# A change to a kernel

A Trainium2 kernel in Tile. Each change is traced through the code before it is run; then its result is given, and at the end why.

## The inputs

From the reference program:

~~~python
D_MODEL = 2048
BATCH = 1
SEQ = 256
DEPTH = 1
HEAD_DIM = 128
ATTN_GROUPS = ((128, 1), (512, 4), (2048, 16))
N_GROUPS = 3
ATTN_HEADS_PER_GROUP = 8
ATTN_QKV_WIDTH = N_GROUPS * ATTN_HEADS_PER_GROUP * HEAD_DIM
ATTN_OUT_WIDTH = ATTN_HEADS_PER_GROUP * HEAD_DIM
HGRN_HEADS = 8
HGRN_KEY_DIM = 128
HGRN_VAL_DIM = 128
HGRN_WIDTH = HGRN_HEADS * HGRN_KEY_DIM
HGRN_CHUNK = 64
ROPE_THETA = 10000.0
NORM_EPS = 1e-6
D_FF = -(-8 * D_MODEL // (3 * 256)) * 256
IN_COLS = 3 * ATTN_QKV_WIDTH + 4 * HGRN_WIDTH + 2 * D_MODEL
kernel_name = "hybrid_dilated_attn_hgrn2_gated_block"
_drawn_inputs = setup_inputs
def setup_inputs(seed: int = 0) -> dict:
    key = jax.random.key(seed)
    ks = jax.random.split(key, 16)
    f32 = jnp.float32
    def w(k, shape, fan_in):
        return jax.random.normal(k, shape, f32) * (fan_in ** -0.5)
    def gain(k, shape):
        return 1.0 + 0.02 * jax.random.normal(k, shape, f32)
    return {
        "x": jax.random.normal(ks[0], (BATCH, SEQ, D_MODEL), f32),
        "w_in": w(ks[1], (DEPTH, D_MODEL, IN_COLS), D_MODEL),
        "w_attn_branch": w(ks[2], (DEPTH, ATTN_OUT_WIDTH, D_MODEL), ATTN_OUT_WIDTH),
        "w_hgrn_branch": w(ks[3], (DEPTH, HGRN_HEADS * HGRN_VAL_DIM, D_MODEL), HGRN_HEADS * HGRN_VAL_DIM),
        "w_mix_out": w(ks[4], (DEPTH, D_MODEL, D_MODEL), D_MODEL),
        "hgrn_lower_bounds": 0.1 * jax.random.normal(ks[5], (DEPTH + 1, HGRN_WIDTH), f32),
        "hgrn_norm_gain": gain(ks[6], (DEPTH, HGRN_HEADS * HGRN_VAL_DIM)),
        "norm_mix_pre": gain(ks[7], (DEPTH, D_MODEL)),
        "norm_mix_post": gain(ks[8], (DEPTH, D_MODEL)),
        "w_ffn_gate_up": w(ks[9], (DEPTH, D_MODEL, 2 * D_FF), D_MODEL),
        "w_ffn_down": w(ks[10], (DEPTH, D_FF, D_MODEL), D_FF),
        "norm_ffn_pre": gain(ks[11], (DEPTH, D_MODEL)),
        "norm_ffn_post": gain(ks[12], (DEPTH, D_MODEL)),
    }
def setup_inputs(seed=0):
    import zlib
    import numpy as np
    out = dict(_drawn_inputs(seed))
    spreads = {}
    factors = {'hgrn_lower_bounds': 5.505,
     'hgrn_norm_gain': 3.56,
     'norm_mix_post': 3.467,
     'norm_ffn_pre': 3.494,
     'norm_ffn_post': 5.042}
    for name, (base, spread) in spreads.items():
        noise = np.random.default_rng([zlib.crc32(name.encode()), seed]).standard_normal(out[name].shape)
        drawn = base * np.exp(spread * noise) if base else spread * noise
        out[name] = __import__('jax').numpy.asarray(drawn.astype(out[name].dtype))
    for name, factor in factors.items():
        out[name] = (out[name] * factor).astype(out[name].dtype)
    return out
~~~

## The kernel

This version passes the check below. Parts that the changes do not touch are left out, as marked.

~~~python
from collections import deque
from contextlib import ExitStack
from itertools import product
import numpy as np
import concourse.bacc as bacc
import concourse.bass as bass
import concourse.tile as tile
from concourse import mybir
from concourse._compat import with_exitstack
from concourse.bass_utils import run_bass_kernel_spmd
from concourse.masks import make_identity
F32 = mybir.dt.float32
F32R = mybir.dt.float32r
I32 = mybir.dt.int32
AF = mybir.ActivationFunctionType
OP = mybir.AluOpType
P = 128
S = 256
D = 2048
KD = D // P
FF = 5632
KF = FF // P
HD = 128
HW = 1024
EPS = 1e-6
QSCALE = HD ** -0.5
LEVELS = (1, 2, 4, 8, 16, 32)
COL_Q, COL_K, COL_V = 0, 3072, 6144
COL_QR, COL_FR, COL_IR, COL_GR = 9216, 10240, 11264, 12288
COL_GA, COL_GB = 13312, 15360
H7 = (0, 1, 2)
PLAIN = [(m, 0) for m in range(KD // 2)]
GATE_UP = [(3, 0), (4, 0), (0, 1), (5, 0), (1, 1), (6, 0), (2, 1), (7, 0)]
MIX = [
# ... lines 35 to 38 left out
PLACE = (0, 2, 1, 3)
DOWN = [[(m, m in by7) for m in range(KF // 2)] for by7 in (range(4, 20, 3), range(3, 19, 3))]
N_F, N_RAW, N_SPLIT, AHEAD, WARM, BRIDGE = 15, 3, 3, 2, 8, 6
class Block:
    def __init__(self, kind, w, nk, col, xs, evac, pre=None, mid=None, post=None):
        self.kind, self.w, self.nk, self.col = kind, w, nk, col
        self.xs, self.evac = xs, evac
        self.pre, self.mid, self.post = pre, mid, post
        self.per = 4 if kind == "W" else 2
        self.width = 1024 // self.per
        self.steps = nk // self.per
        self.banks = None
class Wide:
    def __init__(self, w, cols, order, xs, seven, evac, flip, prep=None, pre=None, mid=None,
                 turn=None, halves=False):
        self.w, self.cols, self.order, self.xs, self.seven = w, cols, order, xs, seven
        self.evac, self.flip, self.prep, self.pre, self.mid = evac, flip, prep, pre, mid
        self.turn, self.halves, self.post = turn, halves, None
        self.last7 = max((i for i, (m, s) in enumerate(order) if s), default=None)
        self.bank, self.open, self.rest = {}, set(), None
class Joined:
    def __init__(self, first, second):
        self.parts, self.n = (first, second), first.shape[-1]
    def __getitem__(self, at):
        rows, c = at
        if c.stop <= self.n:
            return self.parts[0][rows, c]
        return self.parts[1][rows, c.start - self.n : c.stop - self.n]
@with_exitstack
def tile_hybrid_block(ctx: ExitStack, tc: tile.TileContext, t, out):
    nc = tc.nc
    PSUM = bass.MemoryType.PSUM
    cpool = ctx.enter_context(tc.tile_pool(name="cpool", bufs=1, reuse_waits="tile"))
    stream = ctx.enter_context(tc.tile_pool(name="stream", bufs=1, reuse_waits="tile"))
    rpool = ctx.enter_context(tc.tile_pool(name="rpool", bufs=1, reuse_waits="tile"))
    hpool = ctx.enter_context(tc.tile_pool(name="hpool", bufs=1, reuse_waits="tile"))
    accp = ctx.enter_context(tc.tile_pool(name="accp", bufs=4, space=PSUM))
    auxp = ctx.enter_context(tc.tile_pool(name="auxp", bufs=4, space=PSUM))
    ctx.enter_context(tc.manual_schedule())
    serial = [0]
    def nm(s):
        serial[0] += 1
        return f"{s}_{serial[0]}"
    def rslot(s):
        return rpool.tile([P, 1024], F32R, tag="r", bufs=16, name=nm(s))
    def hslot(s):
        return hpool.tile([P, 2, 512], F32, tag="h", bufs=4, name=nm(s))
    def aux():
        return auxp.tile([P, 512], F32, tag="aux", name=nm("aux"))
    def acc_bank():
        return accp.tile([P, 512], F32, tag="acc", name=nm("acc"))
    def p3(s, dtype, n, bufs, tag=None):
        return wide_pool[-1].tile([P, n], dtype, tag=tag or s, bufs=bufs, name=nm(s))
    def small(s, n=8, bufs=6):
        return cpool.tile([P, n], F32, tag=f"small{n}", bufs=bufs, name=nm(s))
    def mm(ps, lhsT, rhs, start, stop):
        nc.tensor.matmul(ps, lhsT, rhs, start=start, stop=stop, skip_group_check=True)
    def rsqrt_mean(dst, ss, n, bias=None):
        w = ss.shape[-1]
        v, y, a = (small(s)[:, :w] for s in ("v", "y", "a"))
        bias = bias or (eps[:, 0:1], eps[:, 1:2])
        nc.scalar.activation(y, ss, AF.Ln, scale=1.0 / n, bias=bias[0])
        nc.scalar.activation(y, y, AF.Exp, scale=-0.5)
        nc.vector.tensor_scalar(v, ss, -0.5 / n, bias[1], op0=OP.mult, op1=OP.add)
        if w == 1:
            nc.vector.scalar_tensor_tensor(out=a, in0=y, scalar=v, in1=y, op0=OP.mult, op1=OP.mult)
        else:
            nc.vector.tensor_mul(a, y, y)
            nc.vector.tensor_mul(a, a, v)
        nc.vector.scalar_tensor_tensor(
            out=dst, in0=a, scalar=1.5, in1=y, op0=OP.add, op1=OP.mult
        )
    warm = cpool.tile([P, 512], mybir.dt.bfloat16, name="warm")
    nc.vector.memset(warm, 0.0)
    ones = cpool.tile([P, P], F32, name="ones")
    nc.gpsimd.memset(ones, 1.0)
    ident = cpool.tile([P, P], F32, name="ident")
    make_identity(nc, ident)
    eps = cpool.tile([P, 16], F32, name="eps")
    nc.gpsimd.memset(eps[:, 0:1], EPS)
    nc.gpsimd.memset(eps[:, 1:2], -0.5 * EPS)
    rowg = cpool.tile([48, P], F32, name="rowg")
    nc.scalar.dma_start(rowg[0:16], t["norm_mix_pre"][0].rearrange("(a p) -> a p", p=P))
    nc.gpsimd.dma_start(rowg[16:32], t["norm_ffn_pre"][0].rearrange("(a p) -> a p", p=P))
    nc.gpsimd.dma_start(
        rowg[32:48], t["hgrn_lower_bounds"].rearrange("l (a p) -> (l a) p", p=P)
    )
    nc.scalar.preload_act_table_set("natural_log_exp_and_others")
    colg = cpool.tile([P, 48], F32, name="colg")
    r1c = cpool.tile([P, 2], F32, name="r1c")
    rzc = cpool.tile([P, 2], F32, name="rzc")
    r2c = cpool.tile([P, 2], F32, name="r2c")
    r3c = cpool.tile([P, 2], F32, name="r3c")
    rowb = cpool.tile([P, S], F32, name="rowb")
    dram = ctx.enter_context(
        tc.tile_pool(name="dram", bufs=1, space=bass.MemoryType.DRAM, reuse_waits="tile")
    )
    ph1 = ExitStack()
    kp = ph1.enter_context(tc.tile_pool(name="kp", bufs=1, reuse_waits="tile"))
    amask = kp.tile([P, 2, 512], F32, name="amask")
    lmask = kp.tile([P, len(LEVELS), 64], F32, name="lmask")
    tabs = kp.tile([P, 4, S], F32, name="tabs")
    lb = kp.tile([P, 120], F32, name="lb")[:, :8]
    lb1 = kp.tile([P, 8], F32, name="lb1")
    ph0 = ExitStack()
    wide_pool = [ph0.enter_context(tc.tile_pool(name="p0", bufs=1, reuse_waits="tile"))]
    cs = wide_pool[0].tile([P, 2, S], F32, name="cs")
    gainr = wide_pool[0].tile([P, HW], F32, name="gainr")
    fp = []
    def fslot(s):
        return fp[0].tile([P, 1024], F32, tag="f", bufs=N_F, name=nm(s))
    def ptile(s):
        pool, n = (wide_pool[-1], 2) if wide_pool else (fp[0], 5)
        return pool.tile([P, 512], F32, tag="p", bufs=n, name=nm(s))
    def end_phase0():
        flush(evacs)
        ph0.close()
        wide_pool.pop()
        fp.append(ph1.enter_context(tc.tile_pool(name="fp", bufs=1, reuse_waits="tile")))
        attnT.append(Split("attnT", 8))
        recT.append(Split("recT", 8))
    blocks, chunks, wides, steps = [], [], [], []
    items_pre = {}
    items, slots, loaded = [], [], [0]
    def add(*args, **kw):
        b = Block(*args, **kw)
        blocks.append(b)
        for c in range(b.steps):
            j = len(chunks)
            if c % 2 == 0:
                slots.append(lambda j=j: load_pair(j))
            items.append((chunks, j, len(slots) - 1))
            chunks.append([b, c, None, None, None])
    def add_wide(w, nk, col, xs, ev, post=None):
        for i in range(2):
            add("W", w, nk, col + 256 * i, xs, both_halves(ev, i), post=post if i == 0 else None)
    def both_halves(ev, i):
        def go(banks):
            s = ptile("sum").rearrange("p (h t) -> p h t", h=2)
            for n, ps in enumerate(banks):
                nc.scalar.activation(s[:, n, :], ps[:, S:], AF.Copy)
            for n, ps in enumerate(banks):
                nc.vector.tensor_add(s[:, n, :], ps[:, :S], s[:, n, :])
            yield from ev(i, s)
        return go
    def add_wide_block(*args, **kw):
        b = Wide(*args, **kw)
        wides.append(b)
        for i in range(len(b.order)):
            n = len(steps)
            slots.append(lambda n=n: load_wide(n))
            items.append((steps, n, len(slots) - 1))
            steps.append([b, i, None, None])
    def load_upto(n):
        while loaded[0] <= min(n, len(slots) - 1):
            slots[loaded[0]]()
            loaded[0] += 1
    def raw_slot():
        return stream.tile([P, 2048], F32, tag="raw", bufs=N_RAW, name=nm("raw"))
    def load_pair(j):
        raw = raw_slot()
        for i in range(2):
            b, c = chunks[j + i][:2]
            dst = chunks[j + i][2] = raw[:, i * 1024 : (i + 1) * 1024]
            rows = b.per * P
            src = b.w[c * rows : (c + 1) * rows, b.col : b.col + b.width]
            nc.sync.dma_start(
                dst.rearrange("p (k c) -> p k c", k=b.per),
                src.rearrange("(k p) c -> p k c", p=P),
            )
    def load_wide(n, pieces=None):
# ... lines 210 to 215 left out
        raw = steps[n][2]
        for g, ks in pieces or ((0, (0, 1)), (1, (0, 1))):
            at = g * 1024 + ks[0] * 512
            src = b.w[
                (2 * m + ks[0]) * P : (2 * m + ks[-1] + 1) * P, b.cols[g] : b.cols[g] + 512
            ]
            nc.sync.dma_start(
                raw[:, at : at + 512 * len(ks)].rearrange("p (k c) -> p k c", k=len(ks)),
                src.rearrange("(k p) c -> p k c", p=P),
            )
    pre, pre_in = {}, {}
    def weight_sums(jobs):
        for n in jobs:
            x = fp[0].tile([P, 2048], F32, tag="pre", bufs=1, name=nm("pre"))
# ... lines 230 to 246 left out
            pre[n] = dram.tile([P, 2048], F32, name=nm("presum"))
            nc.scalar.dma_start(pre[n], x)
            yield
    def fetch_sums(i):
        if i < len(items) and items[i][0] is steps:
            n = items[i][1]
            if n in pre:
                pre_in[n] = [rslot("s").bitcast(F32) for _ in range(2)]
                for h in range(2):
                    nc.sync.dma_start(pre_in[n][h], pre[n][:, h * 1024 : (h + 1) * 1024])
    def ahead_of_time():
        if fp and back:
            advance(back)
    def split(i):
        if i < len(items):
            kind, n = items[i][:2]
            (split_wide if kind is steps else split_chunk)(n)
    def prepare(i):
        split(i + AHEAD)
        fetch_sums(i + AHEAD + 2)
        if i + AHEAD < len(items):
            load_upto(items[i + AHEAD][2] + N_RAW)
    def multiply(i):
        kind, n = items[i][:2]
        if kind is chunks:
            multiply_chunk(n)
            return
        b, c = steps[n][:2]
        def between():
            if b.mid:
                b.mid(c)
                prepare(i)
            advance_lanes()
        multiply_wide(n, between=between)
    def wslot():
        return stream.tile([P, 2048], F32R, tag="w", bufs=N_SPLIT, name=nm("w"))
    def split_chunk(j):
        raw, w = chunks[j][2], wslot()
        chunks[j][3:] = wh, wl = w[:, :1024], w[:, 1024:]
        nc.scalar.activation(wh, raw, AF.Copy)
        nc.vector.tensor_sub(wl, raw, wh.bitcast(F32))
    def split_first(n, at):
        b, i, raw = steps[n][:3]
        if steps[n][3] is None:
            steps[n][3] = wslot(), p3("wl", F32R, 2048, 3)
        hi, lo = steps[n][3]
        c = slice(at * 512, (at + 1) * 512)
        nc.scalar.activation(hi[:, c], raw[:, c], AF.Copy)
        nc.vector.tensor_sub(lo[:, c], raw[:, c], hi[:, c].bitcast(F32))
    def multiply_chunk(j, sides=(0, 1)):
# ... lines 297 to 300 left out
        for s in sides:
            if s == 1 and c == 0 and b.mid:
                b.mid()
            for kk in range(b.per):
                k = b.per * c + kk
                first, last = k == 0, k == b.nk - 1
                xh, xl, both = b.xs(k)
                if b.kind == "N":
                    ps = b.banks[s]
                    sh, sl = (x[:, s * P : (s + 1) * P] for x in (xh, xl))
                    mm(ps, sh, wh[:, kk, :], first, False)
                    mm(ps, sh, wl[:, kk, :], False, False)
                    mm(ps, sl, wh[:, kk, :], False, last)
                    continue
                h, l = (w[:, kk, s * P : (s + 1) * P] for w in (wh, wl))
                pair = [(b.banks[s], h, both), (b.banks[s][:, :S], l, xh)]
                for i, (ps, x, y) in enumerate(pair if k % 2 == 0 else pair[::-1]):
                    mm(ps, x, y, first and i == 0, last and i == 1)
    def split_wide(n):
        b, i, raw = steps[n][:3]
# ... lines 321 to 323 left out
        if (b, i) == spare:
            hi = p3("spare", F32R, 2048, 1, "sum")
            lo = Joined(p3("spare", F32R, 1536, 4, "d"), p3("spare", F32R, 512, 4, "d"))
            nc.scalar.activation(hi, raw, AF.Copy)
            for c in (slice(0, 1536), slice(1536, 2048)):
                nc.vector.tensor_sub(lo[:, c], raw[:, c], hi[:, c].bitcast(F32))
# ... lines 330 to 332 left out
        if not by7:
            for c in (slice(0, 1024), slice(1024, 2048)) if b.halves else (slice(0, 2048),):
                nc.scalar.activation(hi[:, c], raw[:, c], AF.Copy)
                next(prep, None)
                nc.vector.tensor_sub(lo[:, c], raw[:, c], hi[:, c].bitcast(F32))
# ... lines 338 to 340 left out
        if by7 == 2:
            for c, x in zip((slice(0, 1024), slice(1024, 2048)), pre_in.pop(n)):
                nc.scalar.activation(hi[:, c], x, AF.Copy)
                nc.vector.tensor_sub(lo[:, c], x, hi[:, c].bitcast(F32))
            dhi, dlo = p3("dh", F32R, 1536, 4, "d"), p3("dl", F32R, 1536, 4, "d")
            nc.scalar.activation(dhi, d, AF.Copy)
            nc.vector.tensor_sub(dlo, d, dhi.bitcast(F32))
            steps[n][3] = hi, lo, dhi, dlo
            return
        s = p3("sum", F32, 2048, 1)
        nc.vector.tensor_sub(
            s[:, :1024].rearrange("p (a c) -> p a c", a=2),
            raw[:, 512:1536].rearrange("p (a c) -> p a c", a=2),
            raw[:, None, :512].to_broadcast([P, 2, 512]),
        )
        nc.scalar.activation(hi[:, :1024], s[:, :1024], AF.Copy)
        nc.vector.tensor_add(s[:, 1024:1536], raw[:, 512:1024], s[:, 512:1024])
        nc.vector.tensor_sub(s[:, 1536:], raw[:, 1536:], s[:, 1024:1536])
        nc.scalar.activation(hi[:, 1024:], s[:, 1024:], AF.Copy)
        next(prep, None)
        dhi, dlo = p3("dh", F32R, 1536, 4, "d"), p3("dl", F32R, 1536, 4, "d")
        nc.scalar.activation(dhi, d, AF.Copy)
        for c in (slice(0, 1024), slice(1024, 2048)):
            nc.vector.tensor_sub(lo[:, c], s[:, c], hi[:, c].bitcast(F32))
# ... lines 365 to 367 left out
    def multiply_wide(n, sides=(0, 1), groups=(0, 1), between=lambda: None):
        b, i = steps[n][:2]
        m, by7 = b.order[i]
        def bank(key, side):
            if key not in b.bank:
                b.bank[key] = acc_bank() if b.flip != (side == 1) else aux()
            return b.bank[key]
        def prod(key, x, w, j, last=False):
            ps = bank(key, 0 if type(key) is tuple else 1)
            wh, wl = (v[:, j * 512 : (j + 1) * 512] for v in w)
            mm(ps, x[0], wh, key not in b.open, False)
            mm(ps, x[0], wl, False, False)
            mm(ps, x[1], wh, False, last)
            b.open.add(key)
        def act_of(s, k):
            return [x[:, s * P : (s + 1) * P] for x in b.xs(2 * m + k)[:2]]
# ... lines 384 to 397 left out
        t, d, sums = w[:2], w[2:], b.seven(m)
        at = PLACE if by7 == 2 else range(4)
        last = i == b.last7
        def by_raw():
            prod((0, 1), act_of(0, 1), d, 2)
            prod((0, 0), sums(3), d, 0)
            prod("p1", act_of(0, 0), d, 1, last)
        def by_sums():
            prod("p6", sums(1), t, at[2], last)
            prod("p5", sums(0), t, at[1], last)
            prod("p7", sums(2), t, at[0], last)
            prod((1, 1), act_of(1, 1), t, at[3])
        first, second = (by_raw, by_sums) if b.prep or last else (by_sums, by_raw)
        first()
        between()
        second()
    def gather(b):
        e = {k: p3("e", F32, 512, 6) for k in ((0, 1), (1, 1), (0, 0), (1, 0))}
        x = b.bank
        nc.scalar.activation(e[0, 1], x["p1"], AF.Copy)
        nc.vector.tensor_add(e[1, 1], x["p6"], e[0, 1])
        nc.vector.tensor_add(e[0, 0], x["p5"], e[1, 1])
        nc.vector.tensor_add(e[1, 0], x["p7"], e[0, 0])
        nc.vector.tensor_add(e[1, 1], x["p7"], e[1, 1])
        b.rest = e
# ... lines 423 to 435 left out
    def sums_of(dst):
        return lambda n: (dst[:, 0, n, :], dst[:, 1, n, :])
    x7, y7 = {}, {}
    def pair_sums(src, out, slot, pairs=H7):
        for m in pairs:
            f = ptile("f").rearrange("p (k t) -> p k t", k=2)
            x = src.slots[m]
            nc.vector.tensor_add(f, x[:, :, 0, :].bitcast(F32), x[:, :, 1, :].bitcast(F32))
            dst = slot().rearrange("p (z n t) -> p z n t", z=2, n=4)
            yield
            for part in seven_sums(f, dst):
                yield
                part()
            out[m] = sums_of(dst)
            yield
    class Split:
        def __init__(self, s, nk, slot=rslot):
            self.flat = [slot(s) for _ in range(nk // 2)]
            self.slots = [x.rearrange("p (k z t) -> p k z t", k=2, z=2) for x in self.flat]
            self.there = set()
        def __call__(self, k):
            x = self.slots[k // 2]
            both = self.flat[k // 2][:, k % 2 * 512 : k % 2 * 512 + 512]
            return x[:, k % 2, 0, :], x[:, k % 2, 1, :], both
        def f32(self, k):
            return self(k)[0].bitcast(F32)
        def put(self, n, src):
            self.high(n, src)
            self.low(n, src)
        def high(self, n, src):
            nc.scalar.activation(self.slots[n][:, :, 0, :], src, AF.Copy)
        def low(self, n, src):
            x = self.slots[n]
            nc.vector.tensor_sub(x[:, :, 1, :], src, x[:, :, 0, :].bitcast(F32))
            self.there.add(n)
        def after(self, q):
            def x(k):
                while k // 2 not in self.there:
                    advance(q)
                return self(k)
            return x
        def turned(self, src, n0, n):
            for i in range(n):
                ps = aux()
                for kk in range(2):
                    for b in range(2):
                        at = kk * S + b * P
                        c = (2 * i + kk) * P
                        nc.tensor.transpose(ps[:, at : at + P], src[:, b, c : c + P], ident)
                yield
                self.put(n0 + i, ps.rearrange("p (k t) -> p k t", k=2))
                yield
    def transpose_in(src, gcol, dst, c, apart=False):
        ps = []
        for k in (2 * c, 2 * c + 1):
            if apart or not ps:
                bank = aux()
            ps.append(bank[:, :S] if apart else bank[:, (k % 2) * S : (k % 2 + 1) * S])
            for b in range(2):
                nc.tensor.transpose(
                    ps[-1][:, b * P : (b + 1) * P],
                    src[k // 4][:, b, (k % 4) * P : (k % 4 + 1) * P],
                    ident,
                )
        def high(kk):
            k = 2 * c + kk
            nc.scalar.activation(dst(k)[0], ps[kk], AF.Copy, scale=gcol[:, k : k + 1])
        def low(kk):
            k = 2 * c + kk
            nc.vector.scalar_tensor_tensor(
                out=dst(k)[1], in0=ps[kk], scalar=gcol[:, k : k + 1],
                in1=dst.f32(k), op0=OP.mult, op1=OP.subtract,
            )
        if apart:
            return high, low
        high(0), high(1), low(0), low(1)
    def row_broadcast(dst, rc):
        ds = [small("diag", P, 2) for _ in range(2)]
        for b in range(2):
            nc.vector.tensor_scalar(ds[b], ident, rc[:, b : b + 1], None, op0=OP.mult)
        yield
        yield
        yield
        ps = aux()
        for b in range(2):
            mm(ps[:, b * P : (b + 1) * P], ones[:, :P], ds[b], True, True)
        yield
        nc.scalar.activation(dst, ps[:, :S], AF.Copy)
    def by_rows(row, n):
        return row[:, None, :].to_broadcast([P, n, S])
    evacs, turns, lanes, queue = deque(), deque(), [deque(), deque()], deque()
    back = deque()
    ready = set()
    def advance(q):
        if q:
            try:
                next(q[0])
            except StopIteration:
                q.popleft()
                return
    def flush(q):
        while q:
            advance(q)
    def advance_lanes():
        for lane in lanes:
            if not lane and queue:
                lane.append(queue.popleft())
            advance(lane)
    def flush_lanes():
        while queue or any(lanes):
            advance_lanes()
    xt = [hslot("x") for _ in range(4)]
    xv = t["x"][0].rearrange("(b p) c -> p b c", p=P)
    xT = Split("xT", KD)
    def load_x(j, lo=0, hi=512):
        nc.sync.dma_start(xt[j][:, :, lo:hi], xv[:, :, j * 512 + lo : j * 512 + hi])
    def sumsq(dst, pieces):
        for j, x in enumerate(pieces):
            for b in range(2):
                junk = ptile("junk")
                nc.scalar.activation(
                    junk, x[:, b, :], AF.Square, accum_out=dst[:, 4 * b + j : 4 * b + j + 1]
                )
                yield
    def add_parts(dst, ss):
        nc.vector.tensor_reduce(
            dst, ss.rearrange("p (b j) -> p b j", b=2), op=OP.add, axis=mybir.AxisListType.X
        )
    def opening():
        ss, s2 = small("ss"), small("s2")
        yield from sumsq(ss, xt)
        nc.sync.dma_start(gainr, t["hgrn_norm_gain"].to_broadcast([P, HW]))
        nc.sync.dma_start(cs, t["rope"])
        add_parts(s2[:, :2], ss)
# ... lines 570 to 575 left out
        for _ in range(24):
# ... lines 577 to 582 left out
        nc.sync.dma_start(amask, t["amask"])
        nc.sync.dma_start(lmask, t["lmask"])
    def bounds():
        for _ in range(2):
            yield
        ps = aux()
        nc.tensor.transpose(ps[:, :48], rowg, ident[:48, :48])
        yield
        nc.vector.tensor_copy(colg[:, 16:48], ps[:, 16:48])
# ... lines 592 to 605 left out
    def keep_warm(n):
        ps = aux()
        for _ in range(n):
            mm(ps, warm[:, :P], warm, True, True)
    def start():
        keep_warm(WARM)
        ps = aux()
        nc.tensor.transpose(ps[:, :16], rowg[:16], ident[:16, :16])
        nc.vector.tensor_copy(colg[:, :16], ps[:, :16])
        high, low = transpose_in(xt, colg, xT, 0, True)
        for kk in range(2):
            high(kk)
            low(kk)
            split_first(0, kk)
        keep_warm(BRIDGE)
# ... lines 621 to 625 left out
    def more_x(c):
        if 0 < c < KD // 2 - 1:
            transpose_in(xt, colg, xT, c + 1)
        if c == 2:
            lanes[1].append(pair_sums(xT, x7, lambda: rslot("so")))
    fT, qT, gN, iN = {}, {}, {}, {}
    def evac_f(half):
        def ev(i, src):
            while "lb" not in ready:
                yield
            if i == 0:
                fT[half] = fslot("f").rearrange("p (h t) -> p h t", h=4)
            dst = fT[half]
            d = dst[:, 2 * i : 2 * i + 2, :]
# ... lines 640 to 649 left out
    def evac_qr(half, then=None):
        def ev(i, src):
            if i == 0:
                qT[half] = fslot("q").rearrange("p (h t) -> p h t", h=4)
            d = qT[half][:, 2 * i : 2 * i + 2, :]
            s = ptile("sig").rearrange("p (h t) -> p h t", h=2)
            nc.vector.tensor_mul(d, src, by_rows(rowb, 2))
            nc.scalar.activation(s, d, AF.Sigmoid)
            yield
            nc.vector.tensor_mul(d, d, s)
            if i == 1 and then:
                then()
        return ev
    def totals(b, then):
        while "r1c" not in ready:
            yield
        keys = ((0, 0), (0, 1), (1, 0), (1, 1))
        if b.rest:
            for key in keys:
                nc.vector.tensor_add(b.rest[key], b.bank[key], b.rest[key])
            yield
        for key in keys:
            then(key, b.rest[key] if b.rest else b.bank[key])
            if key == (0, 1):
                yield
    waits = {}
    def stored(names, func):
        def ev(b):
            def then(key, src):
                s, g = key
                e = b.rest[key] if b.rest else eslot()
                nc.scalar.activation(e, src, func, scale=r1c[:, s : s + 1])
                if names[g] not in waits:
                    waits[names[g]] = dram.tile([S, 512], F32, name=nm("waits"))
                nc.scalar.dma_start(waits[names[g]][s * P : (s + 1) * P, :], e)
            return totals(b, then)
        return ev
    def evac_i(b):
        def then(key, src):
            s, g = key
            if s == 0:
                iN[g] = hslot("v")
            nc.scalar.activation(iN[g][:, s, :], src, AF.Copy, scale=r1c[:, s : s + 1])
        return totals(b, then)
    def evac_g(b):
        def then(key, src):
            s, g = key
            if s == 0:
                gN[g] = hslot("g")
            d = gN[g][:, s, :]
            nc.scalar.activation(d, src, AF.Silu, scale=r1c[:, s : s + 1])
            nc.vector.tensor_mul(d, d, gainr[:, g * 512 : (g + 1) * 512])
            if key == (1, 1):
                nc.scalar.preload_act_table_set("sigmoid_and_others")
        return totals(b, then)
    def nslot(s):
        return fslot(s).rearrange("p (b c) -> p b c", b=2)
    def fetch(dst, key, rows, **sizes):
        nc.sync.dma_start(dst, waits[key].rearrange(rows, **sizes))
    def fetch_values(half):
        for g in range(3):
            vN[half, g] = nslot("v")
            fetch(vN[half, g], ("v", g, half), "(j two) c -> j two c", two=2)
    def fetch_gate(key, slot):
        def go():
            gates[key] = slot("gate")
            fetch(gates[key], key, "(b p) c -> p b c", p=P)
        return go
    qkT, vN = {}, {}
    def evac_rope(key, tab, then=None):
        cos = tabs[:, tab, :]
        sin = tabs[:, tab + 1, :]
        def ev(i, src):
            if i == 0:
                qkT[key] = fslot("qk").rearrange("p (h t) -> p h t", h=4)
            yield
            w = ptile("w").rearrange("p (h t) -> p h t", h=2)
            for o, n in ((0, 64), (64, 0)):
                nc.vector.tensor_mul(
                    w[o : o + 64], src[n : n + 64],
                    sin[n : n + 64, None, :].to_broadcast([64, 2, S]),
                )
            yield
# ... lines 733 to 743 left out
    def attention(half, h):
        o = None
        for par in range(2):
            own = slice(par * P, (par + 1) * P)
            ps = aux()
            for g in range(3):
                q, k = qkT["q", half, g], qkT["k", half, g]
                if g == 0:
                    mm(ps[:, :S], q[:, h, own], k[:, h, :], True, True)
                else:
                    mm(ps[:, P * (g + 1) : P * (g + 2)], q[:, h, own], k[:, h, own], True, True)
            yield
            p = ptile("p")
            m = small("m")
            nc.vector.tensor_tensor_reduce(
                out=p, in0=ps, in1=amask[:, par, :], scale=1.0, scalar=3e38,
                op0=OP.add, op1=OP.min, accum_out=m[:, 0:1],
            )
            nc.scalar.activation(p, p, AF.Exp, scale=-1.0, bias=m[:, 0:1], accum_out=m[:, 1:2])
            yield
            nc.vector.reciprocal(m[:, 2:3], m[:, 1:2])
            nc.vector.tensor_scalar(p, p, m[:, 2:3], None, op0=OP.mult)
            yield
            yield
            ps = aux()
            for c in range(4):
                cols = slice(c * P, (c + 1) * P)
                nc.tensor.transpose(ps[:, cols], p[:, cols], ident)
            yield
            pt = ptile("pt")
            nc.scalar.activation(pt, ps, AF.Copy)
            yield
            if o is None:
                o = aux()
            for c in range(4):
                v = vN[half, max(c - 1, 0)][:, c if c < 2 else par, h * P : (h + 1) * P]
                mm(o[:, own], v, pt[:, c * P : (c + 1) * P], c == 0, c == 3)
            yield
        hi, lo, _ = attnT[0](4 * half + h)
        ov = o[:, :S].rearrange("p (two j) -> p two j", two=2)
        nc.scalar.activation(hi.rearrange("p (j two) -> p two j", two=2), ov, AF.Copy)
        nc.vector.tensor_sub(
            lo.rearrange("p (j two) -> p two j", two=2), ov,
            attnT[0].f32(4 * half + h).rearrange("p (j two) -> p two j", two=2),
        )
        yield
    def recurrence(half):
        q, f, g = qT[half], fT[half], gN[half]
        q = q.rearrange("p h t -> p (h t)")
        f = f.rearrange("p h t -> p (h t)")
        def spans(x, w):
            return x.rearrange("p (n w) -> p n w", w=w)
        kk, at, x = fslot("kk"), fslot("at"), fslot("x")
        nc.gpsimd.memset(at, 0.0)
        nc.scalar.preload_act_table_set("natural_log_exp_and_others")
        nc.vector.tensor_scalar(kk, f, -1.0, 1.0, op0=OP.mult, op1=OP.add)
        yield
        nc.vector.tensor_mul(x, q, kk)
        yield
        nc.vector.tensor_mul(q, q, f)
        yield
        ps = aux()
        for e in range(8):
            mm(ps[:, e : e + 1], x[:, e * P : (e + 1) * P], ones[:, 0:1], True, True)
        yield
        nc.vector.copy_predicated(
            at.rearrange("p (e t) -> p e t", e=8),
            ident[:, None, :].to_broadcast([P, 8, P]).bitcast(I32),
            ps[:, :8, None].to_broadcast([P, 8, P]),
        )
        ends, used, end = fslot("end"), 0, f
        for lev, w in enumerate(LEVELS):
            ps = aux()
            for e in range(8):
                es = slice(e * P, (e + 1) * P)
                mm(
                    spans(ps[:, e * 64 : (e + 1) * 64], w), kk[:, es],
                    spans(q[:, es], 2 * w)[:, :, w:], True, True,
                )
            yield
            nc.vector.copy_predicated(
                at.rearrange("p (e n w) -> p e n w", e=8, w=2 * w)[:, :, :, w:],
                lmask[:, lev, :].rearrange("p (n w) -> p n w", w=w)[:, None, :, :]
                .to_broadcast([P, 8, 64 // w, w]).bitcast(I32),
                ps.rearrange("p (e n w) -> p e n w", e=8, w=w),
            )
            n = 1024 // (2 * w)
            end = spans(end, 2)
            for x, l, r in ((kk, slice(0, w), 1), (q, slice(w, 2 * w), 0)):
                y = spans(x, 2 * w)[:, :, l]
                nc.vector.tensor_mul(y, y, end[:, :, r : r + 1].to_broadcast([P, n, w]))
            new = ends[:, used : used + n]
            used += n
            nc.vector.tensor_mul(new, end[:, :, 0], end[:, :, 1])
            end = new
            yield
            yield
        qe, ke = (x.rearrange("p (e c t) -> p e c t", e=8, c=2) for x in (q, kk))
        ps = aux()
        for e in range(8):
            mm(ps[:64, e * 64 : (e + 1) * 64], ke[:, e, 0, :], qe[:, e, 1, :], True, True)
        yield
        nc.scalar.activation(
            at.rearrange("p (e t) -> p e t", e=8)[:64, :, 64:],
            ps[:64].rearrange("p (e t) -> p e t", e=8), AF.Copy,
        )
        end = spans(end, 2)
        for x, c in ((ke, 0), (qe, 1)):
            nc.vector.tensor_mul(
                x[:, :, c, :], x[:, :, c, :],
                end[:, :, 1 - c : 2 - c].to_broadcast([P, 8, 64]),
            )
        yield
        yield
        ps = aux()
        qh, kh = (x.rearrange("p (h t) -> p h t", h=4) for x in (q, kk))
        for h in range(4):
            mm(ps[:, h * P : (h + 1) * P], kh[:, h, :P], qh[:, h, P:], True, True)
        yield
        a2 = ptile("a2")
        nc.scalar.activation(a2, ps, AF.Copy)
        yield
        v = iN[half]
        ath = at.rearrange("p (h t) -> p h t", h=4)
        o = [aux(), aux()]
        for h in range(4):
            hs = slice(h * P, (h + 1) * P)
            mm(o[0][:, hs], ath[:, h, :P], v[:, 0, hs], True, True)
            mm(o[1][:, hs], a2[:, hs], v[:, 0, hs], True, False)
            mm(o[1][:, hs], ath[:, h, P:], v[:, 1, hs], False, True)
        yield
        ss, rr = small("ss"), small("rr")
# ... lines 876 to 885 left out
        yield
        rt = fslot("rt").rearrange("p (b c) -> p b c", b=2)
        for i in range(2):
            for h in range(4):
# ... lines 890 to 896 left out
        for j in range(2):
            ps = aux()
            for h in range(2):
                for i in range(2):
                    hs = slice((2 * j + h) * P, (2 * j + h + 1) * P)
                    nc.tensor.transpose(
                        ps[:, h * S + i * P : h * S + (i + 1) * P], rt[:, i, hs], ident
                    )
            recT[0].put(2 * half + j, ps.rearrange("p (h t) -> p h t", h=2))
# ... lines 906 to 908 left out
    def evac_gate(key):
        def go(banks):
            d = gates[key] = hslot("gate")
            for i in range(2):
                nc.scalar.activation(
                    d[:, i, :], banks[i], AF.Sigmoid, scale=r1c[:, i : i + 1]
                )
                yield
        return go
    yT = []
    part = {}
    def evac_rec_branch(j):
        def go(banks):
            part[j] = rslot("part").bitcast(F32).rearrange("p (b c) -> p b c", b=2)
            for i in range(2):
                nc.vector.tensor_mul(part[j][:, i, :], banks[i], gates["r", j][:, i, :])
                yield
        return go
    def evac_attn_branch(j):
        def go(banks):
            if not yT:
                yT.append(Split("yT", KD))
            y = gates["a", j]
            for i in range(2):
                nc.vector.tensor_mul(y[:, i, :], banks[i], y[:, i, :])
                nc.vector.tensor_add(y[:, i, :], y[:, i, :], part[j][:, i, :])
                yield
            turns.append(yT[0].turned(y, 2 * j, 2))
        return go
    zg, hx, gpost, zss = {}, {}, [], []
    h_t, hT = {}, []
    def begin_mix():
# ... lines 941 to 943 left out
        for j in range(2):
            gpost.append(rslot("gpost").bitcast(F32))
            nc.scalar.dma_start(
                gpost[j],
                t["norm_mix_post"][:, j * 1024 : (j + 1) * 1024].to_broadcast([P, 1024]),
            )
        for j in range(4):
            hx[j] = rslot("hx").bitcast(F32).rearrange("p (b c) -> p b c", b=2)
            nc.scalar.dma_start(hx[j], xv[:, :, j * 512 : (j + 1) * 512])
    def mix_sum(j, i, b):
        f = b.rest[i, j % 2]
        nc.vector.tensor_add(f, b.bank[i, j % 2], f)
    def mix_square(j, i, b):
        sq = zss[0][:, 4 * i + j : 4 * i + j + 1]
        nc.scalar.activation(ptile("junk"), b.rest[i, j % 2], AF.Square, accum_out=sq)
    def mix_gain(j, i, b):
        if j not in zg:
            zg[j] = p3("zg", F32, 1024, 4, "so").rearrange("p (b c) -> p b c", b=2)
        nc.vector.tensor_mul(
            zg[j][:, i, :], b.rest[i, j % 2],
            gpost[j // 2][:, (j % 2) * 512 : (j % 2 + 1) * 512],
        )
    def evac_mix(b):
        parts = [(j, i) for i in range(2) for j in range(2)]
        for j, i in parts:
            mix_sum(j, i, b)
        yield
        for j, i in parts:
            mix_square(j, i, b)
            mix_gain(j, i, b)
            yield
    def residual(j, lo=0, hi=512, sides=(0, 1), spread=True):
        if j not in h_t:
            h_t[j] = hslot("h")
        h = h_t[j]
        for i in sides:
            z, x, r = zg[j][:, i, lo:hi], hx[j][:, i, lo:hi], rzc[:, i : i + 1]
            if i == 1 and spread:
                nc.scalar.activation(z, z, AF.Copy, scale=r)
                nc.gpsimd.tensor_add(h[:, i, lo:hi], z, x)
            else:
                nc.vector.scalar_tensor_tensor(
                    out=h[:, i, lo:hi], in0=z, scalar=r, in1=x, op0=OP.mult, op1=OP.add
                )
    def residual_of(m, sides=(0, 1), spread=True):
        residual(m // 2, m % 2 * 256, m % 2 * 256 + 256, sides, spread)
    def turn_side(m, s):
        ps = aux()
        for kk in range(2):
            c = (m % 2 * 2 + kk) * P
            nc.tensor.transpose(
                ps[:, kk * P : (kk + 1) * P], h_t[m // 2][:, s, c : c + P], ident
            )
        t = slice(s * P, (s + 1) * P)
        for kk in range(2):
            k = 2 * m + kk
            nc.scalar.activation(
                hT[0](k)[0][:, t], ps[:, kk * P : (kk + 1) * P], AF.Copy,
                scale=colg[:, 16 + k : 17 + k],
            )
        for kk in range(2):
# ... lines 1005 to 1012 left out
        def mix(s, g, which=(0, 1)):
            for k in which:
                multiply_wide(n + k, (s,), (g,))
        def norm(s, base):
            rsqrt_mean(rzc[:, s : s + 1], zss[0][:, 4 * s + 3 : 4 * s + 4], D, base)
        def ffn(m, s, between=lambda: None):
            multiply_wide(n + 2 + m, (s,), (0,))
            between()
            multiply_wide(n + 2 + m, (s,), (1,))
        def turn(m, s):
            return lambda: turn_side(m, s)
# ... lines 1024 to 1068 left out
    def more_h(c):
        if c + 1 < KD // 2:
            transpose_in(h_t, colg[:, 16:32], hT[0], c + 1)
        if c == 3:
            mix_gain(3, 1, wides[last_mix])
            residual_of(6)
            residual_of(7)
            lanes[0].append(second_norm())
# ... lines 1077 to 1091 left out
    def end_phase1():
        ph1.close()
        p3 = ctx.enter_context(tc.tile_pool(name="p3", bufs=1, reuse_waits="tile"))
        wide_pool.append(p3)
    def eslot(s="e"):
        return p3(s, F32, 512, 6, "e")
    act_t, h7 = [], {}
    def turn_act(u):
        x = rslot("act").bitcast(F32)
        dst = x.rearrange("p (k t) -> p k t", k=4)
        for i in range(2):
            ps = aux() if now[0].flip else acc_bank()
            for kk in range(2):
                for s in range(2):
                    at, c = kk * S + s * P, (2 * i + kk) * P
                    nc.tensor.transpose(ps[:, at : at + P], u[s][:, c : c + P], ident)
            nc.scalar.activation(
                dst[:, 2 * i : 2 * i + 2, :], ps.rearrange("p (k t) -> p k t", k=2), AF.Copy
            )
        act_t.append(dram.tile([P, 1024], F32, name=nm("acts")))
        nc.scalar.dma_start(act_t[-1], x)
    act_in, prepared = [], [0]
    def fetch_act(upto):
        while len(act_in) <= min(upto, 2 * len(act_t) - 1, KF // 2 - 1):
            x = rslot("act").bitcast(F32)
            nc.sync.dma_start(x, act_t[len(act_in) % (KF // 4)])
            act_in.append(x.rearrange("p (k t) -> p k t", k=4))
    now = [None]
    def evac_first(b):
        while "r2" not in ready:
            yield
        g, u = ([eslot(n) for _ in range(2)] for n in ("g", "u"))
        for s in range(2):
            nc.scalar.activation(g[s], b.bank[s, 0], AF.Silu, scale=r2c[:, s : s + 1])
        yield
        for s in range(2):
            nc.vector.tensor_mul(u[s], b.bank[s, 1], g[s])
        turns.append(u)
    def evac_ffn(b):
        e, x = b.rest, b.bank
        for key in ((0, 0), (0, 1), (1, 0), (1, 1)):
            nc.vector.tensor_add(e[key], x[key], e[key])
            s, g = key
            if g == 0:
                nc.scalar.activation(e[key], e[key], AF.Silu, scale=r2c[:, s : s + 1])
        yield
        for s in range(2):
            nc.vector.tensor_mul(e[s, 1], e[s, 1], e[s, 0])
        turns.append([e[0, 1], e[1, 1]])
    fss, fz, fpost, parts_of, a7 = [], {}, [], {}, {}
    def begin_down():
        nc.scalar.preload_act_table_set("natural_log_exp_and_others")
        fss.append(small("fss"))
        for j in range(2):
            fpost.append(rslot("fpost").bitcast(F32))
            nc.scalar.dma_start(
                fpost[j],
                t["norm_ffn_post"][:, j * 1024 : (j + 1) * 1024].to_broadcast([P, 1024]),
            )
# ... lines 1151 to 1166 left out
    def act(k):
        return parts_of[k // 2](k % 2)
    def down_sum(j, i, b):
        f = b.rest[i, j % 2]
        nc.vector.tensor_add(f, b.bank[i, j % 2], f)
    def down_square(j, i, b):
        sq, r2 = fss[0][:, 4 * i + j : 4 * i + j + 1], r2c[:, i : i + 1]
        nc.scalar.activation(ptile("junk"), b.rest[i, j % 2], AF.Square, scale=r2, accum_out=sq)
    def down_gain(j, i, b):
        if i == 0:
            fz[j] = p3("fz", F32, 1024, 4, "so").rearrange("p (b c) -> p b c", b=2)
        nc.vector.scalar_tensor_tensor(
            out=fz[j][:, i, :], in0=b.rest[i, j % 2], scalar=r2c[:, i : i + 1],
            in1=fpost[j // 2][:, (j % 2) * 512 : (j % 2 + 1) * 512],
            op0=OP.mult, op1=OP.mult,
        )
    def evac_down(b):
        parts = [(j, i) for i in range(2) for j in range(2)]
        for j, i in parts:
            down_sum(j, i, b)
        yield
        for j, i in parts:
            down_square(j, i, b)
            down_gain(j, i, b)
            yield
    def so_far_of(ss, i):
        b = small("base")
        nc.vector.tensor_reduce(
            b[:, 0:1], ss[:, 4 * i : 4 * i + 3], op=OP.add, axis=mybir.AxisListType.X
        )
        nc.vector.tensor_scalar(b[:, 0:1], b[:, 0:1], 1.0 / D, EPS, op0=OP.mult, op1=OP.add)
        nc.vector.tensor_scalar(b[:, 1:2], b[:, 0:1], -0.5, None, op0=OP.mult)
        return b[:, 0:1], b[:, 1:2]
# ... lines 1200 to 1209 left out
        def store(j, lo=0, hi=512, eng=nc.sync):
            z = fz[j][:, i, lo:hi]
            nc.vector.scalar_tensor_tensor(
                out=z, in0=z, scalar=r3, in1=h_t[j][:, i, lo:hi], op0=OP.mult, op1=OP.add
            )
            eng.dma_start(out[0, i * P : (i + 1) * P, j * 512 + lo : j * 512 + hi], z)
# ... lines 1216 to 1222 left out
    def start_recurrence():
        lanes[0].append(recurrence(0))
        lanes[0].append(recurrence(1))
    def start_attention(half):
        def go():
            queue.extend(attention(half, h) for h in range(4))
        return go
    def begin_branches():
        while ("rec", 1) not in ready:
            advance_lanes()
    def begin_wides():
        flush(lanes[0])
        flush(evacs)
        while 1 not in h7:
            advance(lanes[1])
    def more_y(c):
        if c == 3:
            lanes[1].append(y_sums())
    def y_sums():
        while not {0, 1} <= yT[0].there:
            yield
        yield from pair_sums(yT[0], y7, lambda: rslot("so"), (0, 1))
    def make_room(c):
        if c == 2:
            flush(evacs)
            flush(back)
            end_phase1()
# ... lines 1250 to 1278 left out
        key, slot = (("r", j), nslot) if j < 4 else (("a", j - 4), hslot)
# ... lines 1280 to 1325 left out
        kind, n, _ = items[i]
# ... lines 1327 to 1352 left out
        for _ in range(2):
# ... lines 1354 to 1374 left out
_INS = [
# ... lines 1376 to 1395 left out
    lmask = np.zeros((P, len(LEVELS), 64), np.float32)
    for lev, w in enumerate(LEVELS):
# ... lines 1398 to 1400 left out
def kernel(**inputs):
# ... lines 1402 to 1408 left out
    for name, a in arrays.items():
        args[name] = nc.dram_tensor(
            f"in_{name}", a.shape, mybir.dt.from_np(a.dtype), kind="ExternalInput"
        ).ap()
    out = nc.dram_tensor("out_0_dram", (1, S, D), F32, kind="ExternalOutput").ap()
# ... lines 1414 to 1418 left out
~~~

## The check

Each version is built for the chip and then run in the instruction-level simulator with its race detector on. The run must end, and the outputs must be finite and agree with the reference within bounds. A version can fail by a data race, a semaphore race, a deadlock, NaN or inf, wrong values, a read of memory that it has not written, or a refusal by the build. The simulator fills memory that was never written with NaN and refuses most reads of bytes that still belong to an earlier tile. Tile gives a tile its slot at its first write; tiles of one tag take their slots in the order in which the code first writes them, while other ready work may be reordered; a deadlock over slots is found when the kernel is built.

## Change 1, to the kernel above

~~~diff
--- before.py
+++ after.py
@@ -112,6 +112,8 @@
     nc.vector.memset(warm, 0.0)
     ones = cpool.tile([P, P], F32, name="ones")
     nc.gpsimd.memset(ones, 1.0)
+    onesr = cpool.tile([P, P], F32R, name="onesr")
+    nc.vector.tensor_copy(onesr, ones)
     ident = cpool.tile([P, P], F32, name="ident")
     make_identity(nc, ident)
     eps = cpool.tile([P, 16], F32, name="eps")
@@ -793,40 +795,72 @@
         f = f.rearrange("p h t -> p (h t)")
         def spans(x, w):
             return x.rearrange("p (n w) -> p n w", w=w)
-        kk, at, x = fslot("kk"), fslot("at"), fslot("x")
+        kk, at, ends = (fslot(n) for n in ("kk", "at", "end"))
+        x = hslot("x").rearrange("p b c -> p (b c)")
+        hl = [
+            hpool.tile([P, 2, 512], F32R, tag="h", bufs=4, name=nm("hl")),
+            fp[0].tile([P, 2, 512], F32R, tag="f", bufs=N_F, name=nm("hl")),
+        ]
         nc.gpsimd.memset(at, 0.0)
         nc.scalar.preload_act_table_set("natural_log_exp_and_others")
         nc.vector.tensor_scalar(kk, f, -1.0, 1.0, op0=OP.mult, op1=OP.add)
+        used, end = 0, f
+        def high(c, n, src):
+            nc.scalar.activation(hl[c][:, 0, :], src[:, n * 512 : (n + 1) * 512], AF.Copy)
+        def low(c, n, src):
+            nc.vector.tensor_sub(
+                hl[c][:, 1, :], src[:, n * 512 : (n + 1) * 512], hl[c][:, 0, :].bitcast(F32)
+            )
+        def added(c):
+            ps = aux()
+            for n in range(2):
+                mm(ps, onesr, hl[c][:, n, :], n == 0, n == 1)
+            return ps
         yield
         nc.vector.tensor_mul(x, q, kk)
+        high(0, 0, x)
+        high(1, 1, x)
         yield
         nc.vector.tensor_mul(q, q, f)
-        yield
-        ps = aux()
-        for e in range(8):
-            mm(ps[:, e : e + 1], x[:, e * P : (e + 1) * P], ones[:, 0:1], True, True)
-        yield
-        nc.vector.copy_predicated(
-            at.rearrange("p (e t) -> p e t", e=8),
-            ident[:, None, :].to_broadcast([P, 8, P]).bitcast(I32),
-            ps[:, :8, None].to_broadcast([P, 8, P]),
-        )
-        ends, used, end = fslot("end"), 0, f
+        nc.vector.tensor_mul(ends[:, 512:], spans(q, 2)[:, :, 1], spans(kk, 2)[:, :, 0])
+        low(0, 0, x)
+        yield
+        low(1, 1, x)
+        ps = [added(0)]
+        yield
+        ps.append(added(1))
+        high(0, 1, ends)
+        for c in range(2):
+            nc.vector.copy_predicated(
+                at[:, c * 512 : (c + 1) * 512].rearrange("p (e t) -> p e t", e=4),
+                ident[:, None, :].to_broadcast([P, 4, P]).bitcast(I32),
+                ps[c].rearrange("p (e t) -> p e t", e=4),
+            )
+            if c == 0:
+                low(0, 1, ends)
+                yield
         for lev, w in enumerate(LEVELS):
-            ps = aux()
-            for e in range(8):
+            ps = aux() if w > 1 else added(0)
+            for e in range(8) if w > 1 else ():
                 es = slice(e * P, (e + 1) * P)
                 mm(
-                    spans(ps[:, e * 64 : (e + 1) * 64], w), kk[:, es],
+                    spans(ps[: P - w, e * 64 : (e + 1) * 64], w), kk[:, e * P : (e + 1) * P - w],
                     spans(q[:, es], 2 * w)[:, :, w:], True, True,
                 )
             yield
-            nc.vector.copy_predicated(
-                at.rearrange("p (e n w) -> p e n w", e=8, w=2 * w)[:, :, :, w:],
-                lmask[:, lev, :].rearrange("p (n w) -> p n w", w=w)[:, None, :, :]
-                .to_broadcast([P, 8, 64 // w, w]).bitcast(I32),
-                ps.rearrange("p (e n w) -> p e n w", e=8, w=w),
-            )
+            if w < 32:
+                nc.vector.copy_predicated(
+                    at[: P - w].rearrange("p (e n w) -> p e n w", e=8, w=2 * w)[:, :, :, w:],
+                    lmask[: P - w, lev, :].rearrange("p (n w) -> p n w", w=w)[:, None, :, :]
+                    .to_broadcast([P - w, 8, 64 // w, w]).bitcast(I32),
+                    ps[: P - w].rearrange("p (e n w) -> p e n w", e=8, w=w),
+                )
+            for n in range(2) if w == 32 else ():
+                nc.scalar.activation(
+                    at[64 * n : 64 * n + 32].rearrange("p (e n w) -> p e n w", e=8, w=w)[:, :, 2 * n + 1, :],
+                    ps[64 * n : 64 * n + 32].rearrange("p (e n w) -> p e n w", e=8, w=w)[:, :, n, :],
+                    AF.Copy,
+                )
             n = 1024 // (2 * w)
             end = spans(end, 2)
             for x, l, r in ((kk, slice(0, w), 1), (q, slice(w, 2 * w), 0)):
~~~

### Trace

1. The diff, hunk by hunk.
- Hunk 1 adds `onesr`, [128,128] F32R in `cpool` (512 bytes per partition), written by a vector copy of `ones`.
- Hunk 2, allocation: `kk`, `at` and `ends` come from tag "f". `x` moves from `fslot` to `hslot` (tag "h", `bufs=4`). `hl[0]` is a new tag "h" tile and `hl[1]` a new tag "f" tile.
- The diagonal sums, formerly eight one-column matmuls, become `added(0)` and `added(1)`, each filling a [128,512] aux bank, with two `copy_predicated` calls.
- Level w=1 now uses products held in `ends[:, 512:]`, summed by `added(0)`.
- Levels w>1 cut rows to `P - w`. Level 32 uses two ScalarE copies in place of the predicated copy.

2. `onesr`: `ones` is written by `nc.gpsimd.memset(ones, 1.0)` before the copy, and 1.0 is exact in F32R. `mm(ps, onesr, hl[c][:, n, :], ...)` has both operands F32R in SBUF, K=128, M=128, N=512, so the output is one 2 KiB bank. The operands are legal.

3. Does the extra space fit? In bytes per partition, phase 1:
- `cpool`: warm 1024, ones 512, onesr 512, ident 512, eps 64, rowg 512, colg 192, four small columns padded to 128, rowb 1024, small8 192, small128 1024, giving 5696.
- `stream`: 3·8192 + 3·8192 = 49152. `rpool`: 65536. `hpool`: 16384.
- `kp`: 4096+1536+4096+480+32 = 10240. `fp`: 15·4096 + 5·2048 + 8192 = 79872.

The sum is 226880, against 224 KiB = 229376. The scratch size set in `kernel` is left out, so this sum shows only that the physical size is kept. The version before stood at 226368, so its reserve must already be under the default 16 KiB. No refusal can be shown here.

4. Are the diagonal values right? Before, `ps[t, e]` was the sum over partitions of x[:, e·128+t]. Now the all-ones stationary operand gives ps[m, t] = Σx[:, t] in every row m, and `ident` picks m = t. With c=0, `high(0,0,x)` and `low(0,0,x)` fill `hl[0]` from columns 0..511. With c=1, `high(1,1,x)` and `low(1,1,x)` fill `hl[1]` from 512..1023. The two matmuls, `n == 0` start and `n == 1` stop, add high and low parts. Values agree.

5. Level 1: `ends[:, 512:]` is q odd times kk even, 512 products in order e·64+n, taken after `tensor_mul(q, q, f)`. The old matmul masked to s = 2n gave the same sum. Is `hl[0]` overwritten too early? `high(0, 1, ends)` is issued after `ps = [added(0)]`, and `low(0, 1, ends)` before the level's `added(0)`. The tile accesses in that order carry the dependencies. Level 1's new ends go to 0..511. Level 2 writes 512..767, after the products have been read. That question closes.

6. Levels 2 to 16: w=2 uses rows 0..125 of each 128-column block, w=16 rows 0..111. A source of a level lies in the first half of a pair, so the last w rows are never sources. For w=32, M=96. The copies take rows 0..31 to group 1 from ps group 0, and rows 64..95 to group 3 from ps group 1. Those are columns 32..63 and 96..127. Both starts, 0 and 64, are the same on input and output. The remaining cross-half part is still the later ps[:64] copy. Indices agree.

7. PSUM: `ps[0]` and `ps[1]` are two aux banks of four, both read before the loop rebinds `ps`. Nothing keeps either beyond its predicated copy, so these do not pin the pool.

8. Now tag "h": who holds its four slots when `recurrence(0)` first writes `x`? `evac_i` does `iN[g] = hslot("v")` for g=0,1. `evac_g` does `gN[g] = hslot("g")` for g=0,1. That is four tiles of 4096 bytes. Are they written before the recurrence? The generator opens with `q, f, g = qT[half], fT[half], gN[half]`, so gN exists. `evac_g` reads `gainr`, a phase 0 tile, and writes both halves in one block.

9. Could `iN` be written later, after `x` is gone? `evac_i` takes `b.bank[key]` with (side, group) keys through `totals`, which is the form of a `Wide` block. The printed wide splits draw on `p3(...)`, hence on `wide_pool`. That list is popped in `end_phase0` and refilled only in `end_phase1`. `fT` and `qT` use `fslot`, which needs `fp`, created in `end_phase0`. So the i block belongs to phase 0. The final phase is too late, since `begin_branches` waits for ("rec", 1). The block list itself is left out, but this placement follows from the pools.

10. When do those tiles free? `v = iN[half]` is read by the `o[0]` and `o[1]` matmuls near the end of the recurrence. `iN[1]` and `gN[1]` serve `recurrence(1)`, which `start_recurrence` appends behind `recurrence(0)` in `lanes[0]`. The lines that read `g` are left out. Even if `gN[0]` were free at once, three slots would stay held by `iN[0]`, `iN[1]` and `gN[1]`.

11. Demand: `nc.vector.tensor_mul(x, q, kk)` is the first write of `x`, and `high(0, 0, x)` the first write of `hl[0]`. Both come from tag "h", and both are live together, as `low(0, 0, x)` reads both. Two slots are wanted where at most one can be free. With 4 + 2 = 6 live tiles on 4 slots, the write must wait for the release of an `iN` or `gN` tile. That release waits for the `o` matmuls, which read `at`, which is filled by `copy_predicated` from `added(0)`, which reads `hl[0]`. The cycle closes on itself. The old code took `x` from `fslot` and no "h" tile inside the recurrence.

12. Tag "f": before, the recurrence took kk, at, x, end, rt. Now it takes kk, at, end, hl[1], rt. The count is unchanged, with `end` taken earlier, so pressure there is no greater in total.

13. Weighing: values, operands and banks hold up, and the space reserve is unseen but not shown broken. The "h" slot cycle is independent of scheduling and is met when slots are assigned during the build. The forecast is a deadlock over slots at `x` or `hl[0]` in `recurrence(0)`. The residual doubt is the left-out block order.

Verdict before the run: it deadlocks (chance of passing: 7 in 100).

### Result

The version deadlocked.

~~~text
DeadlockException: Deadlock detected!
Tile x_524_3558 (needed by I-3586, InstTensorTensor from kernel.py::820) is waiting for a slot of tag 'h' of pool 'hpool' (bufs=4); all of that tag's slots are held by g_91_603, g_92_606, v_421_2731, v_422_2733.
Tile raw_528_3567 (needed by I-3568, InstDMACopy from kernel.py::207) is waiting for a slot of tag 'raw' of pool 'stream' (bufs=3); all of that tag's slots are held by raw_502_3405, raw_511_3462, raw_515_3506.
If the tiles on a line above must be live at the same time, raise bufs= for their tag or give some of them another tag.
  line 1448, in kernel: with tile.TileContext(nc) as tc:
~~~

## Trying a fix

Steps 8 to 11 found this: `x_524_3558` is the recurrence's `hslot("x")`, and g_91, g_92, v_421, v_422 hold all four "h" slots. `raw_528` is a second waiter. Both "h" allocations must move; tag "r" likely has room before `recT` fills.

~~~diff
--- before.py
+++ after.py
@@ -797,7 +797,7 @@
             return x.rearrange("p (n w) -> p n w", w=w)
         kk, at, ends = (fslot(n) for n in ("kk", "at", "end"))
-        x = hslot("x").rearrange("p b c -> p (b c)")
+        x = rslot("x").bitcast(F32)
         hl = [
-            hpool.tile([P, 2, 512], F32R, tag="h", bufs=4, name=nm("hl")),
+            rslot("hl").rearrange("p (b c) -> p b c", b=2),
             fp[0].tile([P, 2, 512], F32R, tag="f", bufs=N_F, name=nm("hl")),
         ]
~~~

Neither tile now asks for an "h" slot. Tag "r" has 16: `xT` holds 8, `attnT` at most 4, and `recT` 2 when `recurrence(1)` starts, so two short-lived tiles fit, and no space is added. The risk left is tag "f", where `ends` and `hl[1]` now live together at the start, one more than `x` alone before, and the `onesr` space. Left-out block order keeps some doubt. Chance of passing: 74 in 100.

The patched version passed the check.

The run confirms that moving `x` and `hl[0]` to tag "r" cures the fault for the check; the patched version was not run on a chip. The pass also clears the forecast's doubts about tag "f" and `onesr` for this check. That "r" has room rested partly on left-out lines: the forecast counts `xT`, `attnT` and `recT`, not `x7` or unseen users. The whole change is kept; two "r" slots are taken for a while.

## Why change 1 failed

The rule comes from the message: tiles live at once need their own slots in the tag, and a slot that only later work can release cannot serve the work that leads to it. Before the change `x` came from `fslot`, and no printed line of the recurrence took an "h" tile, so the held values and gates did no harm.

On a chip. The build stops while the instructions are being ordered, so no program exists and nothing reaches a chip.

The trace in hindsight. The forecast was right, and step 11 decided it.

Step 9 inferred the placement of the i block from the pools, because the block list is left out. Step 10 left open whether `gN[0]` was still held. The message does not name the block's phase, but it settles what rested on both: the two `v` and the two `g` tiles held every slot of the tag, so `x` already waits and `hl[0]` is never reached.

Step 12 is loose. The recurrence takes as many "f" tiles as before, but `ends` and `hl[1]` are now live together at its start, where `x` alone stood beside `kk` and `at`. That is one more at that point, and the pass of the patched version shows that the tag has room for it. Step 3's doubt about the scratch reserve is settled for the check too, since the patched version keeps `onesr` and the same pool sizes.

To carry over. When a change places a temporary in a pool tag, list the tiles of that tag live at its first write. Where they fill the slots, check whether one of them can be released without waiting for work that needs the temporary.
